# A change to a kernel

A Trainium2 kernel in Tile for eight cores. Each change is traced through the code before it is run; then its result is given, and at the end why.

## The inputs

From the reference program:

~~~python
D_MODEL = 1024
BATCH = 1
SEQ = 256
DEPTH = 2
MEM_LEN = 256
HEAD_DIM = D_MODEL // 16
H_NA = 6
H_DIL = 6
H_MEM = 4
W_NA = H_NA * HEAD_DIM
W_DIL = H_DIL * HEAD_DIM
W_MEM = H_MEM * HEAD_DIM
MIX_WIDTH = W_NA + W_DIL + W_MEM
IN_WIDTH = 3 * W_NA + 3 * W_DIL + W_MEM
GRID_W = 64
NA_KH = 8
NA_KW = 16
NA_QROWS = 2
RPB_H = 2 * NA_KH - 1
RPB_W = 2 * NA_KW - 1
DIL_CFG = ((128, 1), (512, 4), (2048, 16))
DIL_QBLOCK = 128
ROPE_THETA = 10000.0
D_FF = 2816
N_EXPERTS = 8
TOP_K = 2
D_FF_EXPERT = 3584
MOE_BLOCK = 256
N_DENSE = (DEPTH + 1) // 2
N_MOE = DEPTH // 2
RMS_EPS = 1e-6
NEG_INF = -1e30
kernel_name = "hybrid_na_dilated_mem_moe_encoder"
_drawn_inputs = setup_float32
def setup_float32(seed: int = 0) -> dict:
    key = jax.random.key(0)
    ks = jax.random.split(key, 24)
    f32 = jnp.float32
    def nrm(k, shape, scale):
        return jax.random.normal(k, shape, f32) * scale
    def gain(k, shape):
        return 1.0 + 0.05 * jax.random.normal(k, shape, f32)
    return {
        "x": nrm(ks[0], (BATCH, SEQ, D_MODEL), 1.0),
        "mem": nrm(ks[1], (BATCH, MEM_LEN, D_MODEL), 1.0),
        "g_attn": gain(ks[2], (DEPTH, D_MODEL)),
        "w_in": nrm(ks[3], (DEPTH, D_MODEL, IN_WIDTH), D_MODEL ** -0.5),
        "g_qk_na": gain(ks[4], (DEPTH, 2, HEAD_DIM)),
        "rpb_na": nrm(ks[5], (DEPTH, H_NA, RPB_H, RPB_W), 0.1),
        "g_qk_dil": gain(ks[6], (DEPTH, 2, HEAD_DIM)),
        "g_mem": gain(ks[7], (DEPTH, D_MODEL)),
        "w_mem_kv": nrm(ks[8], (DEPTH, D_MODEL, 2 * W_MEM), D_MODEL ** -0.5),
        "g_qk_mem": gain(ks[9], (DEPTH, 2, HEAD_DIM)),
        "g_out": gain(ks[10], (DEPTH, MIX_WIDTH)),
        "w_out": nrm(ks[11], (DEPTH, MIX_WIDTH, D_MODEL), MIX_WIDTH ** -0.5),
        "g_ffn": gain(ks[12], (DEPTH, D_MODEL)),
        "w_gate_dense": nrm(ks[13], (N_DENSE, D_MODEL, D_FF), D_MODEL ** -0.5),
        "w_up_dense": nrm(ks[14], (N_DENSE, D_MODEL, D_FF), D_MODEL ** -0.5),
        "w_down_dense": nrm(ks[15], (N_DENSE, D_FF, D_MODEL), D_FF ** -0.5),
        "w_router": nrm(ks[16], (N_MOE, D_MODEL, N_EXPERTS), D_MODEL ** -0.5),
        "w_gate_moe": nrm(ks[17], (N_MOE, N_EXPERTS, D_MODEL, D_FF_EXPERT), D_MODEL ** -0.5),
        "w_up_moe": nrm(ks[18], (N_MOE, N_EXPERTS, D_MODEL, D_FF_EXPERT), D_MODEL ** -0.5),
        "w_down_moe": nrm(ks[19], (N_MOE, N_EXPERTS, D_FF_EXPERT, D_MODEL), D_FF_EXPERT ** -0.5),
    }
def setup_float32(seed=0):
    import zlib
    import numpy as np
    out = dict(_drawn_inputs(seed))
    spreads = {}
    factors = {}
    for name, (base, spread) in spreads.items():
        noise = np.random.default_rng([zlib.crc32(name.encode()), seed]).standard_normal(out[name].shape)
        drawn = base * np.exp(spread * noise) if base else spread * noise
        out[name] = __import__('jax').numpy.asarray(drawn.astype(out[name].dtype))
    for name, factor in factors.items():
        out[name] = (out[name] * factor).astype(out[name].dtype)
    return out
def setup_inputs():
    return {k: jnp.asarray(v).astype(jnp.bfloat16) for k, v in setup_float32(0).items()}
~~~

## The kernel

This version passes the check below. Parts that the changes do not touch are left out, as marked.

~~~python
import numpy as np
import ml_dtypes
import concourse.bass as bass
from concourse import mybir
A = mybir.AluOpType
AF = mybir.ActivationFunctionType
AX = mybir.AxisListType
BF = mybir.dt.bfloat16
F32 = mybir.dt.float32
I32 = mybir.dt.int32
U32 = mybir.dt.uint32
ALL = ("core_a", "core_b", "hbm")
EPS = 1e-6
def input_shard_spec():
    return {
        "w_out": (None, None, ALL),
        "w_gate_dense": (None, None, ALL),
        "w_up_dense": (None, None, ALL),
        "w_down_dense": (None, ALL, None),
        "w_router": (None, ALL, None),
        "w_gate_moe": (None, None, None, ALL),
        "w_up_moe": (None, None, None, ALL),
        "w_down_moe": (None, None, ALL, None),
    }
def _tables():
    bf = ml_dtypes.bfloat16
    p = np.arange(128)
    ident = np.eye(128)
# ... lines 29 to 39 left out
    rope = np.zeros((3, 128, 512), np.float32)
# ... lines 41 to 44 left out
    NEG = -1e30
# ... lines 46 to 65 left out
    flg = np.zeros((8, 128, 4), np.float32)
# ... lines 67 to 70 left out
def kernel(tc, ins, outs):
    nc = tc.nc
    pe, act, dve, pool, sp = nc.tensor, nc.scalar, nc.vector, nc.gpsimd, nc.sync
# ... lines 74 to 79 left out
    pid = nc.partition_id()
    slot = (pid * 11) // 64
    typ = (pid * 11) // 32
    qoff = pid * 128 + typ * 768
    koff = nc.s_assert_within(qoff - slot * 1152 + 384, 384, 2048)
    moff = nc.s_assert_within((pid - typ * 3) * 128 * slot, 0, 128)
# ... lines 86 to 91 left out
    cur = {}
    def ps():
        return cur["pp"].tile([128, 512], F32, name="ps")
    def ct(shape, dt, name):
        return cp.tile(shape, dt, name=name)
    hist = []
    SYNC = mybir.DependencyInfo(mybir.DependencyClass.Sync, mybir.DependencyReason.DATA)
    def stream(out, in_, depth=2, cond=None):
        r = sp.dma_start(out=out, in_=in_) if cond is None else sp.dma_start(out=out, in_=in_, cond=cond)
        r = getattr(r, "ins", r)
        if depth and len(hist) >= depth:
            tc.add_manual_dep(r, hist[-depth].name, SYNC, reason="bounded number of weight loads in flight")
        hist.append(r)
    NOSYNC = mybir.DependencyInfo(mybir.DependencyClass.NoSync, mybir.DependencyReason.DATA)
    def table(name, after=None):
        r = act.preload_act_table_set(name)
        if after is not None:
            tc.add_manual_dep(getattr(r, "ins", r), getattr(after, "ins", after).name, NOSYNC, reason="table switch point")
        return r
    wgu, wd, wh = {}, {}, {}
    def alloc_w(e, pl, off=None):
        kw = lambda o: {} if off is None else {"offset": off + o}
        wgu[e] = pl.tile([128, 8, 896], BF, name=f"wgu{e}", **kw(0))
        wd[e] = pl.tile([128, 3, 1024], BF, name=f"wd{e}", **kw(14336))
    def load_w(e):
        g = ins["w_gate_moe"][0, e].rearrange("(k p) f -> p k f", p=128)
        u = ins["w_up_moe"][0, e].rearrange("(k p) f -> p k f", p=128)
        a = 448 * (e % 2)
        stream(wgu[e][:, :, a:a + 448], g)
        stream(wgu[e][:, :, 448 - a:896 - a], u)
        b = 64 * (1 - e % 2)
        stream(wd[e][:], ins["w_down_moe"][0, e, b:b + 384].rearrange("(k p) d -> p k d", p=128))
        if e % 2 == 0:
            stream(wh[e][64:128], ins["w_down_moe"][0, e, 0:64], depth=3)
            stream(wh[e][0:64], ins["w_down_moe"][0, e + 1, 384:448], depth=3)
    cst = ct([128, 640], BF, "cst")
    ident, flip, tri, blk, swp = (cst[:, i * 128:(i + 1) * 128] for i in range(5))
    identf = ct([128, 128], F32, "identf")
    onesf = ct([128, 128], F32, "onesf")
    onesb = ct([128, 128], BF, "onesb")
    epsb = ct([128, 128], BF, "epsb")
    bufA_ = ct([128, 8, 130], F32, "bufA")
    bufB_ = ct([128, 8, 130], F32, "bufB")
    KV1_ = ct([128, 2, 8, 130], F32, "KV1")
    bufA, bufB, KV1 = (b[:].bitcast(BF) for b in (bufA_, bufB_, KV1_))
    bufC = bufA[:, :, 0:256]
    KV1r = KV1.rearrange("p s k f -> p (s k f)").rearrange("p (r f) -> p r f", r=8)[:, :, 0:512]
    e6s = ct([128, 8, 18], F32, "e6s")
    xall = ct([128, 8, 768], BF, "xall")
    h3 = ct([128, 2, 128], F32, "h3")
    hT3 = ct([128, 256], F32, "hT3")
    wrg = ct([128, 8], F32, "wrg")
    gown = ct([128, 8], F32, "gown")
    epst = ct([128, 1], F32, "epst")
    eps1 = ct([128, 1], F32, "eps1")
    def rsqrt(o, i, scale):
        act.activation(o, i, AF.Ln, bias=eps1[:, 0:1], scale=scale)
        return act.activation(o, o, AF.Exp, scale=-0.5)
    for e in (0, 2, 4):
        wh[e] = wh[e + 1] = wp.tile([128, 1024], BF, name=f"wh{e}")
# ... lines 152 to 154 left out
    OA, OB, OC = 0, 22656, 22656 + 23552
    ov = lambda shape, dt, name, off: ovp.tile(shape, dt, name=name, offset=off)
    gfr = ct([128, 128], BF, "gfr")
    warm = ct([128, 512], BF, "warm")
    def warmup(n):
        w = ps()
        for _ in range(n):
            pe.matmul(w[:], lhsT=warm[:, 0:128], rhs=warm[:], start=True, stop=True)
    with tc.collective(replica_groups=[list(range(8))],
                       shared_outs=[bufA_[:], bufB_[:], KV1_[:], e6s[:], xall[:, :, 0:512]], sems=9) as cc:
        sems = list(cc.sems)
        def gather(i, dst, src):
            cc.remote_dma_broadcast_einops(dst, src, remote_sem=sems[i], repeat="R p f -> S p R f")
            cc.wait_inc(sems[i], 16, acquire=[dst])
        def alltoall(i, dst, src):
            cc.remote_dma_broadcast_einops(dst, src, remote_sem=sems[i], rearrange="R p S f -> S p R f")
            cc.wait_inc(sems[i], 16, acquire=[dst])
        with tc.sbuf_pool(name="early", bufs=1) as ep, tc.tile_pool(name="psum", bufs=8, space=bass.MemoryType.PSUM) as cur["pp"]:
            def et(shape, dt, name):
                return ep.tile(shape, dt, name=name)
            dve.memset(warm[:], 0.0)
            dve.memset(epst[:], 64 * EPS * EPS)
            dve.memset(eps1[:], EPS)
            warmup(8)
            table("natural_log_exp_and_others")
            xn = ov([128, 2, 2, 1024], BF, "xn", OA)
            KV0 = ov([128, 2, 8, 260], BF, "KV0", OA + 8192)
            WS = [ov([128, 8, 3, 128], BF, "WS0", OA + 16512), ov([128, 8, 3, 128], BF, "WS1", OC)]
            Wgu = ov([128, 8, 2, 352], BF, "Wgu", OB)
            Wdd = ov([128, 3, 1024], BF, "Wdd", OB + 11264)
            Wo = [ov([128, 8, 128], BF, "Wo0", OB + 17408), ov([128, 8, 128], BF, "Wo1", OC + 6144)]
            msgC = ov([128, 8, 2, 128], BF, "msgC", OB + 19456)
            bias = ov([128, 2, 2, 256], BF, "bias", OC + 8192)
            rp = ov([128, 2, 2, 2, 256], BF, "rp", OC + 10240)
            B2 = ov([128, 2, 2, 2, 256], BF, "B2", OC + 14336)
            ra = [ov([128, 2, 2, 256], BF, f"ra{l}", OC + 18432 + 2048 * l) for l in range(2)]
            act.dma_start(out=cst[:], in_=cst_d[:, :])
            for t in range(2):
                (act if t else sp).dma_start(out=xn[:, 0, t], in_=x[0, t * 128:(t + 1) * 128, :])
            grow = et([64, 128], BF, "grow")
            for i, n in enumerate(("g_attn", "g_mem", "g_ffn", "g_out")):
                act.dma_start(out=grow[16 * i:16 * i + 16], in_=ins[n].rearrange("l (k p) -> (l k) p", p=128))
            pool.memset(xn[:, 1], 0.0)
            wi = ins["w_in"].rearrange("l (k p) c -> l p k c", p=128)
            wm = ins["w_mem_kv"].rearrange("l (k p) c -> l p k c", p=128)
            def load_attn(l, depth):
                if l == 0:
                    stream(xn[:, 1], mem[0].rearrange("(t p) d -> p t d", p=128), depth, cond=pid >= 6)
                stream(WS[l][:, :, 0, :], wi[l, :, :, bass.ds(qoff, 128)], depth)
                for i in range(2):
                    stream(WS[l][:, :, 1 + i, :], wm[l, :, :, bass.ds(moff + 256 * i, 128)], depth, cond=pid >= 6)
                    stream(WS[l][:, :, 1 + i, :], wi[l, :, :, bass.ds(koff + 384 * i, 128)], depth, cond=pid < 6)
            load_attn(0, 0)
            grq = et([12, 128], BF, "grq")
            for i, n in enumerate(("g_qk_na", "g_qk_dil", "g_qk_mem")):
                pool.dma_start(out=grq[4 * i:4 * i + 4, 0:64], in_=ins[n].rearrange("l i d -> (l i) d"))
                pool.dma_start(out=grq[4 * i:4 * i + 4, 64:128], in_=ins[n].rearrange("l i d -> (l i) d"))
            sel = et([12, 4], BF, "sel")
            pool.dma_start(out=sel[:], in_=sel_d[bass.ds(typ, 1), :, :].rearrange("a p f -> (a p) f"))
            flg = et([128, 4], F32, "flg")
            pool.dma_start(out=flg[:], in_=flg_d[bass.ds(pid, 1), :, :].rearrange("a p f -> (a p) f"))
            rope = et([128, 512], BF, "rope")
# ... lines 217 to 219 left out
            hoff = nc.s_assert_within(pid - typ * 3, 0, 2) * 930
            def load_rpb(l):
                for r in range(4):
                    for hh in range(2):
                        base = rpv[bass.ds(hoff + (l * 2790 + hh * 465 + (7 - r) * 31 + 15 - 63), 1)]
                        src = bass.AP(tensor=base.tensor, offset=base.offset, ap=[[1, 64], [31, 4], [1, 64]])
                        pool.dma_start(out=rp[(r % 2) * 64:(r % 2) * 64 + 64, l, r // 2, hh, :].rearrange("p (a b) -> p a b", a=4), in_=src)
# ... lines 227 to 246 left out
            SS = [et([128, 2, 2], F32, f"SS{l}") for l in range(2)]
            gT = et([128, 64], F32, "gT")
            def transposes(s):
                pts = []
                for k4 in range(0, 8, 4):
                    pt = ps()
                    ptb = pt[:].bitcast(BF).rearrange("p (k t c) -> p k t c", k=4, t=2)
                    for k in range(4):
                        for t in range(2):
                            pe.transpose(ptb[:, k, t, :], xn[:, s, t, (k4 + k) * 128:(k4 + k + 1) * 128], ident)
                    pts.append(pt)
                return pts
            def evac(pts, s, l):
                dst = (KV0, KV1)[l]
                for k in range(8):
                    src = pts[k // 4][:].bitcast(BF)[:, (k % 4) * 256:(k % 4 + 1) * 256]
                    c = 16 * s + l * 8 + k
                    if k % 2:
                        act.activation(dst[:, s, k, 0:256], src, AF.Copy, scale=gT[:, c:c + 1])
                    else:
                        dve.tensor_scalar(dst[:, s, k, 0:256], src, gT[:, c:c + 1], None, A.mult)
# ... lines 268 to 281 left out
            pool.tensor_copy(xresf[:], xres[:])
            for s_ in range(2):
                for t in range(2):
                    act.activation(sq[:], xn[:, s_, t, :], AF.Square, accum_out=SS[0][:, s_, t:t + 1])
            def rope_tables(l):
                for i in range(2):
                    dve.tensor_scalar(ra[l][:, :, i, :], rope[:].rearrange("p (a t) -> p a t", a=2), gqk[:, l * 2 + i:l * 2 + i + 1], None, A.mult)
            def bias_tables(l):
                for hh in range(2):
                    dve.scalar_tensor_tensor(B2[:, l, :, hh, :], rp[:, l, :, hh, :], flg[:, 1:2], bias[:, 1], A.mult, A.add)
            rope_tables(0)
            vz = et([128, 2, 384], BF, "vz")
            pool.memset(vz[:], 0.0)
            def transposed_msg(h, msg, gcol):
                st = msg[:, 256:260].bitcast(F32)
                scr = et([128, 2, 128], BF, "scr_msg")
                pt = ps()
                for t in range(2):
                    pe.transpose(pt[:, t * 128:(t + 1) * 128], h[:, t, :], identf[:])
                    act.activation(scr[:, t], h[:, t, :], AF.Square, accum_out=st[:, t:t + 1])
                dve.tensor_scalar(msg[:, 0:256], pt[:, 0:256], gcol, None, A.mult)
                return pt
            def stats_sum(buf, n):
                return buf[:, :, 256:260].bitcast(F32).rearrange("p r t -> p t r")
            def attention(l, KV, eidx):
                Ssel = et([128, 2], F32, f"Ssel{l}")
# ... lines 308 to 310 left out
                for i in range(2):
                    pj = ps()
                    for k in range(8):
                        rhs = KV[:, 0, k, 0:256] if i == 0 else KV[:, bass.ds(slot, 1), k, 0:256].rearrange("p a f -> p (a f)")
                        pe.matmul(pj[:, 0:256], lhsT=WS[l][:, k, i, :], rhs=rhs, start=(k == 0), stop=(k == 7))
                    pps.append(pj)
                qks = []
                t1 = et([128, 2, 256], BF, "t1")
# ... lines 319 to 325 left out
                for i in range(2):
# ... lines 327 to 336 left out
                    pe.matmul(pr2[:, 0:256], lhsT=swp, rhs=t2[:, i], start=False, stop=True)
                    act.activation(Rq[:, i], pr[:, 256:512], AF.Ln, bias=epst[:, 0:1])
                    act.activation(Rq[:, i], Rq[:, i], AF.Exp, scale=-0.5)
                    dve.tensor_tensor(qk[:, i * 256:(i + 1) * 256], pr2[:, 0:256], Rq[:, i], A.mult)
                bias_tables(l)
                pv = ps()
                rv = et([128, 2], F32, "rv")
                rsqrt(rv[:], Ssel[:], 1 / 1024)
                for t in range(2):
                    for k in range(8):
                        pe.matmul(pv[:, t * 128:(t + 1) * 128], lhsT=KV[:, bass.ds(slot, 1), k, t * 128:(t + 1) * 128].rearrange("p a f -> p (a f)"), rhs=WS[l][:, k, 2, :], start=(k == 0), stop=(k == 7))
                for t in range(2):
                    act.activation(vz[:, t].rearrange("p (h s) -> p h s", s=192)[:, :, 0:64], pv[:, t * 128:(t + 1) * 128].rearrange("p (h s) -> p h s", h=2), AF.Copy, scale=rv[:, t:t + 1])
                psc = [ps() for _ in range(2)]
                for hh in range(2):
                    for t in range(2):
# ... lines 353 to 355 left out
                for t in range(2):
                    for hh in range(2):
                        o = psc[hh][:, t * 256:(t + 1) * 256]
                        hs = slice(hh * 64, hh * 64 + 64)
                        pe.matmul(o, lhsT=qk[hs, t * 128:(t + 1) * 128], rhs=qk[hs, 256:512], start=False, stop=(t == 1))
                PT = et([128, 2, 2, 2, 128], BF, "PT")
                for hh in range(2):
                    mx = et([128, 2], F32, f"mx{hh}")
                    ls = et([128, 2], F32, f"ls{hh}")
                    P = et([128, 2, 256], BF, f"P{hh}")
                    dve.tensor_reduce(mx[:], psc[hh][:].rearrange("p (t k) -> p t k", t=2), AX.X, A.max, negate=True)
# ... lines 367 to 386 left out
                act.activation(sqo[:], po[:, 0:256], AF.Square)
                pst = ps()
                for t in range(2):
                    pe.matmul(pst[:, t:t + 1], lhsT=sqo[:, t * 128:(t + 1) * 128], rhs=onesb[:, 0:1], start=True, stop=True)
                dve.tensor_scalar(msg[:, 256:260].bitcast(F32), pst[:, 0:2], flg[:, 0:1], None, A.mult)
                gather(eidx, bufA_[:], msg_[:])
                if l == 0:
                    dve.tensor_scalar(wrg[:], wr[:], gown[:, 2:3], None, A.mult)
                    dve.tensor_copy(SS[1][:, 1], SS[0][:, 1])
                    evac(transposes(1), 1, 1)
                    load_rpb(1)
                    rope_tables(1)
                warmup(8)
                st = bufA[:, :, 256:260].bitcast(F32)
                gs = et([128, 2, 3], F32, "gs")
                dve.tensor_reduce(gs[:, :, 0:2], st[:, 0:6].rearrange("p (g r) t -> p t g r", r=3), AX.X, A.add)
                dve.tensor_tensor(gs[:, :, 2], st[:, 6, :], st[:, 7, :], A.add)
                rsqrt(gs[:].rearrange("p t g -> p (t g)"), gs[:].rearrange("p t g -> p (t g)"), 1.0)
# ... lines 405 to 415 left out
            alloc_w(3, ovp, OA)
            load_w(3)
            msgB_ = et([128, 130], F32, "msgB")
            msgB = msgB_[:].bitcast(BF)
            transposed_msg(h1, msgB, gown[:, 0:1])
            gather(1, bufB_[:], msgB_[:])
            warmup(10)
            sB = et([128, 2], F32, "sB")
            dve.tensor_reduce(sB[:], stats_sum(bufB, 8), AX.X, A.add)
            table("silu_and_others", after=rsqrt(sB[:], sB[:], 1 / 1024))
            dgf = et([128, 2, 128], F32, "dgf")
            prb = ps()
# ... lines 428 to 430 left out
                pe.matmul(prb[:, t * 128:(t + 1) * 128], lhsT=onesf[:], rhs=dgf[:, t], start=True, stop=True)
            RB = et([128, 256], F32, "RB")
            dve.tensor_copy(RB[:], prb[:, 0:256])
            aT = et([128, 3, 256], BF, "aT")
            for m in range(3):
                n = 128 if m < 2 else 96
                pgu = ps()
                for i in range(2):
                    for k in range(8):
                        pe.matmul(pgu[0:n, i * 256:(i + 1) * 256], lhsT=Wgu[:, k, i, m * 128:m * 128 + n], rhs=bufB[:, k, 0:256], start=(k == 0), stop=(k == 7))
                gg = et([128, 256], F32, f"gg")
                dve.tensor_tensor(gg[0:n], pgu[0:n, 0:256], RB[0:n], A.mult)
                sg = et([128, 256], BF, f"sg{m}")
                last = act.activation(sg[0:n], gg[0:n], AF.Silu)
# ... lines 445 to 469 left out
            warmup(10)
            dve.tensor_reduce(SS[1][:, 0], stats_sum(KV1[:, 0], 8), AX.X, A.add)
            attention(1, KV1, 4)
            alloc_w(5, ovp, OC)
            load_w(5)
            mE = ct([128, 2, 9], F32, "mE")
            pt = ps()
            scr = et([128, 2, 128], BF, "scr_msg")
            for t in range(2):
                pe.transpose(pt[:, t * 128:(t + 1) * 128], h3[:, t, :], identf[:])
                act.activation(scr[:, t], h3[:, t, :], AF.Square, accum_out=mE[:, t, 8:9])
            dve.tensor_copy(hT3[:], pt[:, 0:256])
            pl = ps()
            for t in range(2):
                pe.matmul(pl[:, t * 8:(t + 1) * 8], lhsT=hT3[:, t * 128:(t + 1) * 128], rhs=wrg[:], start=True, stop=True)
            dve.tensor_copy(mE[:, :, 0:8], pl[:, 0:16].rearrange("p (t e) -> p t e", t=2))
            gather(5, e6s[:], mE[:].rearrange("p t j -> p (t j)"))
        with tc.sbuf_pool(name="moe", bufs=1) as mp, tc.tile_pool(name="psg", bufs=1, space=bass.MemoryType.PSUM) as pg4, tc.tile_pool(name="psm", bufs=4, space=bass.MemoryType.PSUM) as cur["pp"]:
            pgs = [pg4.tile([128, 512], F32, name=f"pgu{i}") for i in range(4)]
            for p_ in pgs:
                dve.memset(p_[:], 0.0)
            def mt(shape, dt, name):
                return mp.tile(shape, dt, name=name)
            L = mt([128, 2, 9], F32, "L")
            dve.tensor_reduce(L[:].rearrange("p t j -> p (t j)"), e6s[:].rearrange("p r j -> p j r"), AX.X, A.add)
            rr = mt([128, 2], F32, "rr")
            rsqrt(rr[:], L[:, :, 8], 1 / 1024)
            io8 = mt([128, 8], F32, "io8")
            pool.iota(io8[:], pattern=[[1, 8]], base=0, channel_multiplier=0, allow_small_or_imprecise_dtypes=True)
            io512 = mt([128, 512], F32, "io512")
            pool.iota(io512[:], pattern=[[1, 512]], base=0, channel_multiplier=0, allow_small_or_imprecise_dtypes=True)
            m8 = mt([128, 2, 8], F32, "m8")
            i8 = mt([128, 2, 8], U32, "i8")
            idx = mt([128, 2, 2], F32, "idx")
            M = mt([128, 2, 2, 8], BF, "M")
            MS = mt([128, 2, 8], BF, "MS")
            XS = mt([128, 2, 8], BF, "XS")
            X1 = mt([128, 2, 8], BF, "X1")
            for t in range(2):
                dve.max(m8[:, t], L[:, t, 0:8])
                dve.max_index(i8[:, t], m8[:, t], L[:, t, 0:8])
            dve.tensor_copy(idx[:], i8[:, :, 0:2])
            for t in range(2):
                for j in range(2):
                    dve.tensor_scalar(M[:, t, j], io8[:], idx[:, t, j:j + 1], None, A.is_equal)
                dve.tensor_tensor(MS[:, t], M[:, t, 0], M[:, t, 1], A.add)
                dve.tensor_scalar(X1[:, t], io8[:], idx[:, t, 0:1], None, A.is_gt)
                dve.scalar_tensor_tensor(XS[:, t], io8[:], idx[:, t, 1:2], X1[:, t], A.is_gt, A.add)
            pp1 = ps()
            for t in range(2):
                o = pp1[:, t * 8:(t + 1) * 8]
# ... lines 521 to 540 left out
            S = mt([128, 2, 2, 512], BF, "S")
            for t in range(2):
                for j in range(2):
                    dve.tensor_scalar(S[:, t, j], io512[:], pos[:, t, j:j + 1], None, A.is_equal)
            un = mt([128, 2, 128], BF, "un")
            for t in range(2):
                dve.scalar_tensor_tensor(un[:, t], h3[:, t], rr[:, t:t + 1], gfr[:], A.mult, A.mult)
            px = ps()
            for n, (t, j) in enumerate(((0, 0), (0, 1), (1, 0), (1, 1))):
                pe.matmul(px[:], lhsT=un[:, t], rhs=S[:, t, j], start=(n == 0), stop=(n == 3))
            mX = mt([128, 512], BF, "mX")
            dve.tensor_copy(mX[:], px[:])
            gather(6, xall[:, :, 0:512], mX[:])
            warmup(12)
            pool.memset(xall[:, :, 512:768], 0.0)
            ge = mt([128, 2], F32, "ge")
            g2 = mt([128, 2], F32, "g2")
# ... lines 558 to 564 left out
            SG = mt([128, 2, 512], BF, "SG")
            SGT = mt([128, 2, 4, 128], BF, "SGT")
            def scatter_matrix():
                for t in range(2):
                    dve.tensor_scalar(SG[:, t], S[:, t, 0], g1[:, t:t + 1], None, A.mult)
                    dve.scalar_tensor_tensor(SG[:, t], S[:, t, 1], g2[:, t:t + 1], SG[:, t], A.mult, A.add)
                    pt = ps()
                    for s in range(4):
                        pe.transpose(pt[:].bitcast(BF)[:, s * 128:(s + 1) * 128], SG[:, t, s * 128:(s + 1) * 128], ident)
                    dve.tensor_copy(SGT[:, t].rearrange("p s q -> p (s q)"), pt[:].bitcast(BF)[:, 0:512])
            WHY = "a count of tokens per expert, 256 at most and 512 in all"
            starts = {}
            B = lambda v, lo, hi: nc.s_assert_within(v, lo, hi, skip_runtime_bounds_check_because=WHY)
# ... lines 578 to 599 left out
            SR = lambda eng, a, e: a.shape_from_register(eng.shape_register(e))
            xes = [mt([128, 8, 256], BF, f"xe{i}") for i in range(2)]
            def fetch(e):
                dve.tensor_copy(xes[e % 2][:], xall[:, :, bass.ds(starts[dve, e], 256)])
            def gate_up(e):
                xe, ae = (xes[e % 2] if e else xall[:, :, 0:256]), aes[e % 2]
                H = (slice(0, 64), slice(64, 128))
                where = {}
                for b, pair in enumerate(((0, 3), (1, 4), (2, 5), (6,))):
                    for i, j in enumerate(pair):
                        where[j] = pgs[b][:, i * 256:(i + 1) * 256]
                        for k in range(8):
                            pe.matmul(SR(pe, where[j], e), lhsT=wgu[e][:, k, j * 128:(j + 1) * 128], rhs=SR(pe, xe[:, k, :], e), start=(k == 0), stop=(k == 7))
                even = e % 2 == 0
                for m in range(4):
                    sg = sgs[m % 2]
                    if even:
                        ups, chunks = where[m + 3], ((0,) if m == 0 else (2 * m - 1, 2 * m))
                        gat = lambda c: (where[c // 2], c % 2)
                        part = slice(64, 128) if m == 0 else slice(0, 128)
                    else:
                        ups, chunks = where[m], ((6,) if m == 3 else (2 * m, 2 * m + 1))
                        gat = lambda c: (where[(c + 7) // 2], (c + 1) % 2)
                        part = slice(0, 64) if m == 3 else slice(0, 128)
                    for c in chunks:
                        t_, h_ = gat(c)
                        act.activation(SR(act, sg[H[1 - h_]], e), SR(act, t_[H[h_]], e), AF.Silu)
                    dve.tensor_tensor(ae[part, m], sg[part], ups[part], A.mult)
            def down(e):
                ae = aes[e % 2]
                for d in range(8):
                    if d % 2 == 0:
                        pd = ps()
                    for m in range(4):
                        pe.matmul(SR(pe, pd[:, (d % 2) * 256:(d % 2 + 1) * 256], e), lhsT=(wh[e][:] if m == 3 * (e % 2) else wd[e][:, m - 1 + e % 2])[:, d * 128:(d + 1) * 128], rhs=SR(pe, ae[:, m, :], e), start=(m == 0), stop=(m == 3))
                    if d % 2:
                        eng = act if d % 4 == 1 else dve
                        a, b = (SR(eng, v, 8 + e) for v in (ye[:, d - 1:d + 1], pd[:].rearrange("p (d n) -> p d n", d=2)))
                        if eng is act:
                            act.activation(a, b, AF.Copy)
                        else:
                            dve.tensor_copy(a, b)
                eng = dve if e == 7 else pool
                eng.tensor_copy(yall[:, :, bass.ds(starts[eng, e], 256)], ye)
            fetch(1)
            for e in range(9):
                if e < 8:
                    if e >= 6:
                        wgu[e], wd[e], wh[e] = wgu[e - 6], wd[e - 6], wh[0]
                        load_w(e)
                    gate_up(e)
                    if e + 2 < 8:
                        fetch(e + 2)
                if e == 0:
                    scatter_matrix()
                if e >= 1:
                    down(e - 1)
            alltoall(7, KV1r, yall[:, :, 0:512])
            warmup(16)
            pys = ps()
            for s in range(4):
                for r in range(8):
                    pe.matmul(pys[:, s * 128:(s + 1) * 128], lhsT=KV1r[:, r, s * 128:(s + 1) * 128], rhs=ident, start=(r == 0), stop=(r == 7))
            ys = mt([128, 4, 128], BF, "ys")
            dve.tensor_copy(ys[:].rearrange("p s f -> p (s f)"), pys[:])
            pf = ps()
            for t in range(2):
                for s in range(4):
                    pe.matmul(pf[:, t * 128:(t + 1) * 128], lhsT=SGT[:, t, s, :], rhs=ys[:, s, :], start=(s == 0), stop=(s == 3))
            mF = mt([128, 256], BF, "mF")
            dve.tensor_tensor(mF[:], pf[:, 0:256], h3[:].rearrange("p t f -> p (t f)"), A.add)
            gather(8, bufC, mF[:])
            for t in range(2):
                (sp if t == 0 else act).dma_start(out=out[0, t * 128:(t + 1) * 128, :].rearrange("p (r c) -> p r c", r=8), in_=bufC[:, :, t * 128:(t + 1) * 128])
    es.close()
~~~

## The check

Each version is built for the chip and then run in the instruction-level simulator with its race detector on. The run must end, and the outputs must be finite and agree with the reference within bounds. A version can fail by a data race, a semaphore race, a deadlock, NaN or inf, wrong values, a read of memory that it has not written, or a refusal by the build. The simulator fills memory that was never written with NaN and refuses most reads of bytes that still belong to an earlier tile. Tile gives a tile its slot at its first write; tiles of one tag take their slots in the order in which the code first writes them, while other ready work may be reordered; a deadlock over slots is found when the kernel is built. The race detector takes semaphore waits and drains, with what follows from them, as order. Queue order serves between TensorE's matmuls and transposes, except in the row-tile case below; on another engine it does not order a compute instruction's write after an earlier compute instruction's read, whatever the distance. It also counts as data races, when nothing orders them, two engines on one PSUM bank and 32-partition quadrant, reads included; two matmuls from different row tiles of one tiling mode into one bank and quadrant; and two Pool instructions in which different Q7 cores both read or both write the same 16 partitions, the cores being counted from each operand's start partition. A wait on an engine's compute instruction covers its earlier compute instructions. Most reads of SBUF or PSUM bytes last written under another tensor's name are refused, padding included.

## Change 1, to the kernel above

~~~diff
--- before.py
+++ after.py
@@ -96,13 +96,18 @@
         return cp.tile(shape, dt, name=name)
     hist = []
     SYNC = mybir.DependencyInfo(mybir.DependencyClass.Sync, mybir.DependencyReason.DATA)
-    def stream(out, in_, depth=2, cond=None):
+    def stream(out, in_, depth=2, cond=None, gate=None):
         r = sp.dma_start(out=out, in_=in_) if cond is None else sp.dma_start(out=out, in_=in_, cond=cond)
         r = getattr(r, "ins", r)
         if depth and len(hist) >= depth:
             tc.add_manual_dep(r, hist[-depth].name, SYNC, reason="bounded number of weight loads in flight")
+        if gate is not None:
+            tc.add_manual_dep(r, getattr(gate, "ins", gate).name, SYNC, reason="load held back behind an exchange")
         hist.append(r)
+        return r
     NOSYNC = mybir.DependencyInfo(mybir.DependencyClass.NoSync, mybir.DependencyReason.DATA)
+    def pin(inst, after):
+        tc.add_manual_dep(getattr(inst, "ins", inst), getattr(after, "ins", after).name, NOSYNC, reason="issue order")
     def table(name, after=None):
         r = act.preload_act_table_set(name)
         if after is not None:
@@ -113,17 +118,21 @@
         kw = lambda o: {} if off is None else {"offset": off + o}
         wgu[e] = pl.tile([128, 8, 896], BF, name=f"wgu{e}", **kw(0))
         wd[e] = pl.tile([128, 3, 1024], BF, name=f"wd{e}", **kw(14336))
-    def load_w(e):
+    def load_gu(e, gate=None):
         g = ins["w_gate_moe"][0, e].rearrange("(k p) f -> p k f", p=128)
         u = ins["w_up_moe"][0, e].rearrange("(k p) f -> p k f", p=128)
         a = 448 * (e % 2)
-        stream(wgu[e][:, :, a:a + 448], g)
+        stream(wgu[e][:, :, a:a + 448], g, gate=gate)
         stream(wgu[e][:, :, 448 - a:896 - a], u)
+    def load_d(e):
         b = 64 * (1 - e % 2)
         stream(wd[e][:], ins["w_down_moe"][0, e, b:b + 384].rearrange("(k p) d -> p k d", p=128))
         if e % 2 == 0:
             stream(wh[e][64:128], ins["w_down_moe"][0, e, 0:64], depth=3)
             stream(wh[e][0:64], ins["w_down_moe"][0, e + 1, 384:448], depth=3)
+    def load_w(e, gate=None):
+        load_gu(e, gate)
+        load_d(e)
     cst = ct([128, 640], BF, "cst")
     ident, flip, tri, blk, swp = (cst[:, i * 128:(i + 1) * 128] for i in range(5))
     identf = ct([128, 128], F32, "identf")
@@ -157,7 +166,7 @@
     gfr = ct([128, 128], BF, "gfr")
     warm = ct([128, 512], BF, "warm")
     def warmup(n):
-        w = ps()
+        w = cur["warm"]
         for _ in range(n):
             pe.matmul(w[:], lhsT=warm[:, 0:128], rhs=warm[:], start=True, stop=True)
     with tc.collective(replica_groups=[list(range(8))],
@@ -169,14 +178,14 @@
         def alltoall(i, dst, src):
             cc.remote_dma_broadcast_einops(dst, src, remote_sem=sems[i], rearrange="R p S f -> S p R f")
             cc.wait_inc(sems[i], 16, acquire=[dst])
-        with tc.sbuf_pool(name="early", bufs=1) as ep, tc.tile_pool(name="psum", bufs=8, space=bass.MemoryType.PSUM) as cur["pp"]:
+        with tc.sbuf_pool(name="early", bufs=1) as ep, tc.tile_pool(name="psum", bufs=7, space=bass.MemoryType.PSUM) as cur["pp"], tc.tile_pool(name="psw", bufs=1, space=bass.MemoryType.PSUM) as pwp:
+            cur["warm"] = pwp.tile([128, 512], F32, name="warmps")
             def et(shape, dt, name):
                 return ep.tile(shape, dt, name=name)
             dve.memset(warm[:], 0.0)
             dve.memset(epst[:], 64 * EPS * EPS)
             dve.memset(eps1[:], EPS)
             warmup(8)
-            table("natural_log_exp_and_others")
             xn = ov([128, 2, 2, 1024], BF, "xn", OA)
             KV0 = ov([128, 2, 8, 260], BF, "KV0", OA + 8192)
             WS = [ov([128, 8, 3, 128], BF, "WS0", OA + 16512), ov([128, 8, 3, 128], BF, "WS1", OC)]
@@ -190,25 +199,26 @@
             ra = [ov([128, 2, 2, 256], BF, f"ra{l}", OC + 18432 + 2048 * l) for l in range(2)]
             act.dma_start(out=cst[:], in_=cst_d[:, :])
             for t in range(2):
-                (act if t else sp).dma_start(out=xn[:, 0, t], in_=x[0, t * 128:(t + 1) * 128, :])
+                act.dma_start(out=xn[:, 0, t], in_=x[0, t * 128:(t + 1) * 128, :])
+            table("natural_log_exp_and_others")
             grow = et([64, 128], BF, "grow")
             for i, n in enumerate(("g_attn", "g_mem", "g_ffn", "g_out")):
-                act.dma_start(out=grow[16 * i:16 * i + 16], in_=ins[n].rearrange("l (k p) -> (l k) p", p=128))
-            pool.memset(xn[:, 1], 0.0)
+                pool.dma_start(out=grow[16 * i:16 * i + 16], in_=ins[n].rearrange("l (k p) -> (l k) p", p=128))
+            dve.memset(xn[:, 1].rearrange("p t d -> p (t d)").bitcast(F32), 0.0)
             wi = ins["w_in"].rearrange("l (k p) c -> l p k c", p=128)
             wm = ins["w_mem_kv"].rearrange("l (k p) c -> l p k c", p=128)
             def load_attn(l, depth):
+                stream(WS[l][:, :, 0, :], wi[l, :, :, bass.ds(qoff, 128)], depth)
                 if l == 0:
                     stream(xn[:, 1], mem[0].rearrange("(t p) d -> p t d", p=128), depth, cond=pid >= 6)
-                stream(WS[l][:, :, 0, :], wi[l, :, :, bass.ds(qoff, 128)], depth)
+                a = [stream(WS[l][:, :, 1 + i, :], wm[l, :, :, bass.ds(moff + 256 * i, 128)], depth, cond=pid >= 6) for i in range(2)]
+                b = [stream(WS[l][:, :, 1 + i, :], wi[l, :, :, bass.ds(koff + 384 * i, 128)], 0, cond=pid < 6) for i in range(2)]
                 for i in range(2):
-                    stream(WS[l][:, :, 1 + i, :], wm[l, :, :, bass.ds(moff + 256 * i, 128)], depth, cond=pid >= 6)
-                    stream(WS[l][:, :, 1 + i, :], wi[l, :, :, bass.ds(koff + 384 * i, 128)], depth, cond=pid < 6)
+                    tc.declare_no_dep(b[i], a[i], reason="the two conditions exclude each other")
             load_attn(0, 0)
             grq = et([12, 128], BF, "grq")
             for i, n in enumerate(("g_qk_na", "g_qk_dil", "g_qk_mem")):
-                pool.dma_start(out=grq[4 * i:4 * i + 4, 0:64], in_=ins[n].rearrange("l i d -> (l i) d"))
-                pool.dma_start(out=grq[4 * i:4 * i + 4, 64:128], in_=ins[n].rearrange("l i d -> (l i) d"))
+                pool.dma_start(out=grq[4 * i:4 * i + 4].rearrange("p (a d) -> p a d", a=2), in_=ins[n].rearrange("l i d -> (l i) d").unsqueeze(1).broadcast_to([4, 2, 64]))
             sel = et([12, 4], BF, "sel")
             pool.dma_start(out=sel[:], in_=sel_d[bass.ds(typ, 1), :, :].rearrange("a p f -> (a p) f"))
             flg = et([128, 4], F32, "flg")
@@ -283,12 +293,16 @@
             for s_ in range(2):
                 for t in range(2):
                     act.activation(sq[:], xn[:, s_, t, :], AF.Square, accum_out=SS[0][:, s_, t:t + 1])
-            def rope_tables(l):
+            def rope_tables(l, after=None):
                 for i in range(2):
-                    dve.tensor_scalar(ra[l][:, :, i, :], rope[:].rearrange("p (a t) -> p a t", a=2), gqk[:, l * 2 + i:l * 2 + i + 1], None, A.mult)
-            def bias_tables(l):
+                    r = dve.tensor_scalar(ra[l][:, :, i, :], rope[:].rearrange("p (a t) -> p a t", a=2), gqk[:, l * 2 + i:l * 2 + i + 1], None, A.mult)
+                    if after is not None:
+                        pin(r, after)
+            def bias_tables(l, after=None):
                 for hh in range(2):
-                    dve.scalar_tensor_tensor(B2[:, l, :, hh, :], rp[:, l, :, hh, :], flg[:, 1:2], bias[:, 1], A.mult, A.add)
+                    r = dve.scalar_tensor_tensor(B2[:, l, :, hh, :], rp[:, l, :, hh, :], flg[:, 1:2], bias[:, 1], A.mult, A.add)
+                    if after is not None:
+                        pin(r, after)
             rope_tables(0)
             vz = et([128, 2, 384], BF, "vz")
             pool.memset(vz[:], 0.0)
@@ -299,8 +313,7 @@
                 for t in range(2):
                     pe.transpose(pt[:, t * 128:(t + 1) * 128], h[:, t, :], identf[:])
                     act.activation(scr[:, t], h[:, t, :], AF.Square, accum_out=st[:, t:t + 1])
-                dve.tensor_scalar(msg[:, 0:256], pt[:, 0:256], gcol, None, A.mult)
-                return pt
+                return dve.tensor_scalar(msg[:, 0:256], pt[:, 0:256], gcol, None, A.mult)
             def stats_sum(buf, n):
                 return buf[:, :, 256:260].bitcast(F32).rearrange("p r t -> p t r")
             def attention(l, KV, eidx):
@@ -338,7 +351,8 @@
                     act.activation(Rq[:, i], pr[:, 256:512], AF.Ln, bias=epst[:, 0:1])
                     act.activation(Rq[:, i], Rq[:, i], AF.Exp, scale=-0.5)
                     dve.tensor_tensor(qk[:, i * 256:(i + 1) * 256], pr2[:, 0:256], Rq[:, i], A.mult)
-                bias_tables(l)
+                if l == 0:
+                    bias_tables(0)
                 pv = ps()
                 rv = et([128, 2], F32, "rv")
                 rsqrt(rv[:], Ssel[:], 1 / 1024)
@@ -358,6 +372,7 @@
                         o = psc[hh][:, t * 256:(t + 1) * 256]
                         hs = slice(hh * 64, hh * 64 + 64)
                         pe.matmul(o, lhsT=qk[hs, t * 128:(t + 1) * 128], rhs=qk[hs, 256:512], start=False, stop=(t == 1))
+                warmup(6)
                 PT = et([128, 2, 2, 2, 128], BF, "PT")
                 for hh in range(2):
                     mx = et([128, 2], F32, f"mx{hh}")
@@ -388,15 +403,15 @@
                 pst = ps()
                 for t in range(2):
                     pe.matmul(pst[:, t:t + 1], lhsT=sqo[:, t * 128:(t + 1) * 128], rhs=onesb[:, 0:1], start=True, stop=True)
-                dve.tensor_scalar(msg[:, 256:260].bitcast(F32), pst[:, 0:2], flg[:, 0:1], None, A.mult)
+                lastmsg = dve.tensor_scalar(msg[:, 256:260].bitcast(F32), pst[:, 0:2], flg[:, 0:1], None, A.mult)
                 gather(eidx, bufA_[:], msg_[:])
                 if l == 0:
                     dve.tensor_scalar(wrg[:], wr[:], gown[:, 2:3], None, A.mult)
                     dve.tensor_copy(SS[1][:, 1], SS[0][:, 1])
                     evac(transposes(1), 1, 1)
                     load_rpb(1)
-                    rope_tables(1)
-                warmup(8)
+                    rope_tables(1, lastmsg)
+                warmup(6)
                 st = bufA[:, :, 256:260].bitcast(F32)
                 gs = et([128, 2, 3], F32, "gs")
                 dve.tensor_reduce(gs[:, :, 0:2], st[:, 0:6].rearrange("p (g r) t -> p t g r", r=3), AX.X, A.add)
@@ -417,9 +432,19 @@
             load_w(3)
             msgB_ = et([128, 130], F32, "msgB")
             msgB = msgB_[:].bitcast(BF)
-            transposed_msg(h1, msgB, gown[:, 0:1])
+            lastB = transposed_msg(h1, msgB, gown[:, 0:1])
             gather(1, bufB_[:], msgB_[:])
-            warmup(10)
+            bias_tables(1, lastB)
+            warmup(12)
+            aT = et([128, 3, 256], BF, "aT")
+            def dense_gu(m):
+                n = 128 if m < 2 else 96
+                pgu = ps()
+                for i in range(2):
+                    for k in range(8):
+                        pe.matmul(pgu[0:n, i * 256:(i + 1) * 256], lhsT=Wgu[:, k, i, m * 128:m * 128 + n], rhs=bufB[:, k, 0:256], start=(k == 0), stop=(k == 7))
+                return n, pgu
+            first = dense_gu(0)
             sB = et([128, 2], F32, "sB")
             dve.tensor_reduce(sB[:], stats_sum(bufB, 8), AX.X, A.add)
             table("silu_and_others", after=rsqrt(sB[:], sB[:], 1 / 1024))
@@ -431,13 +456,8 @@
                 pe.matmul(prb[:, t * 128:(t + 1) * 128], lhsT=onesf[:], rhs=dgf[:, t], start=True, stop=True)
             RB = et([128, 256], F32, "RB")
             dve.tensor_copy(RB[:], prb[:, 0:256])
-            aT = et([128, 3, 256], BF, "aT")
             for m in range(3):
-                n = 128 if m < 2 else 96
-                pgu = ps()
-                for i in range(2):
-                    for k in range(8):
-                        pe.matmul(pgu[0:n, i * 256:(i + 1) * 256], lhsT=Wgu[:, k, i, m * 128:m * 128 + n], rhs=bufB[:, k, 0:256], start=(k == 0), stop=(k == 7))
+                n, pgu = first if m == 0 else dense_gu(m)
                 gg = et([128, 256], F32, f"gg")
                 dve.tensor_tensor(gg[0:n], pgu[0:n, 0:256], RB[0:n], A.mult)
                 sg = et([128, 256], BF, f"sg{m}")
@@ -471,7 +491,6 @@
             dve.tensor_reduce(SS[1][:, 0], stats_sum(KV1[:, 0], 8), AX.X, A.add)
             attention(1, KV1, 4)
             alloc_w(5, ovp, OC)
-            load_w(5)
             mE = ct([128, 2, 9], F32, "mE")
             pt = ps()
             scr = et([128, 2, 128], BF, "scr_msg")
@@ -482,21 +501,29 @@
             pl = ps()
             for t in range(2):
                 pe.matmul(pl[:, t * 8:(t + 1) * 8], lhsT=hT3[:, t * 128:(t + 1) * 128], rhs=wrg[:], start=True, stop=True)
-            dve.tensor_copy(mE[:, :, 0:8], pl[:, 0:16].rearrange("p (t e) -> p t e", t=2))
+            lastE = dve.tensor_copy(mE[:, :, 0:8], pl[:, 0:16].rearrange("p (t e) -> p t e", t=2))
+            load_w(5, lastE)
             gather(5, e6s[:], mE[:].rearrange("p t j -> p (t j)"))
         with tc.sbuf_pool(name="moe", bufs=1) as mp, tc.tile_pool(name="psg", bufs=1, space=bass.MemoryType.PSUM) as pg4, tc.tile_pool(name="psm", bufs=4, space=bass.MemoryType.PSUM) as cur["pp"]:
             pgs = [pg4.tile([128, 512], F32, name=f"pgu{i}") for i in range(4)]
             for p_ in pgs:
                 dve.memset(p_[:], 0.0)
+            cur["warm"] = pgs[3]
             def mt(shape, dt, name):
                 return mp.tile(shape, dt, name=name)
+            hg = mt([128, 2, 128], F32, "hg")
+            for t in range(2):
+                pool.tensor_tensor(hg[:, t], h3[:, t], gfr[:], A.mult)
             L = mt([128, 2, 9], F32, "L")
             dve.tensor_reduce(L[:].rearrange("p t j -> p (t j)"), e6s[:].rearrange("p r j -> p j r"), AX.X, A.add)
             rr = mt([128, 2], F32, "rr")
             rsqrt(rr[:], L[:, :, 8], 1 / 1024)
+            un = mt([128, 2, 128], BF, "un")
+            for t in range(2):
+                act.activation(un[:, t], hg[:, t], AF.Copy, scale=rr[:, t:t + 1])
             io8 = mt([128, 8], F32, "io8")
             pool.iota(io8[:], pattern=[[1, 8]], base=0, channel_multiplier=0, allow_small_or_imprecise_dtypes=True)
-            io512 = mt([128, 512], F32, "io512")
+            io512 = mt([128, 512], mybir.dt.int16, "io512")
             pool.iota(io512[:], pattern=[[1, 512]], base=0, channel_multiplier=0, allow_small_or_imprecise_dtypes=True)
             m8 = mt([128, 2, 8], F32, "m8")
             i8 = mt([128, 2, 8], U32, "i8")
@@ -504,17 +531,17 @@
             M = mt([128, 2, 2, 8], BF, "M")
             MS = mt([128, 2, 8], BF, "MS")
             XS = mt([128, 2, 8], BF, "XS")
-            X1 = mt([128, 2, 8], BF, "X1")
+            X2 = mt([128, 2, 2, 8], BF, "X2")
             for t in range(2):
                 dve.max(m8[:, t], L[:, t, 0:8])
                 dve.max_index(i8[:, t], m8[:, t], L[:, t, 0:8])
             dve.tensor_copy(idx[:], i8[:, :, 0:2])
-            for t in range(2):
-                for j in range(2):
-                    dve.tensor_scalar(M[:, t, j], io8[:], idx[:, t, j:j + 1], None, A.is_equal)
-                dve.tensor_tensor(MS[:, t], M[:, t, 0], M[:, t, 1], A.add)
-                dve.tensor_scalar(X1[:, t], io8[:], idx[:, t, 0:1], None, A.is_gt)
-                dve.scalar_tensor_tensor(XS[:, t], io8[:], idx[:, t, 1:2], X1[:, t], A.is_gt, A.add)
+            io4 = io8[:].unsqueeze(1).unsqueeze(1).broadcast_to([128, 2, 2, 8])
+            ix4 = idx[:].unsqueeze(3).broadcast_to([128, 2, 2, 8])
+            dve.tensor_tensor(M[:], io4, ix4, A.is_equal)
+            dve.tensor_tensor(X2[:], io4, ix4, A.is_gt)
+            dve.tensor_tensor(MS[:], M[:, :, 0], M[:, :, 1], A.add)
+            dve.tensor_tensor(XS[:], X2[:, :, 0], X2[:, :, 1], A.add)
             pp1 = ps()
             for t in range(2):
                 o = pp1[:, t * 8:(t + 1) * 8]
@@ -542,14 +569,12 @@
             for t in range(2):
                 for j in range(2):
                     dve.tensor_scalar(S[:, t, j], io512[:], pos[:, t, j:j + 1], None, A.is_equal)
-            un = mt([128, 2, 128], BF, "un")
-            for t in range(2):
-                dve.scalar_tensor_tensor(un[:, t], h3[:, t], rr[:, t:t + 1], gfr[:], A.mult, A.mult)
             px = ps()
             for n, (t, j) in enumerate(((0, 0), (0, 1), (1, 0), (1, 1))):
                 pe.matmul(px[:], lhsT=un[:, t], rhs=S[:, t, j], start=(n == 0), stop=(n == 3))
             mX = mt([128, 512], BF, "mX")
-            dve.tensor_copy(mX[:], px[:])
+            dve.tensor_copy(mX[:, 0:288], px[:, 0:288])
+            act.activation(mX[:, 288:512], px[:, 288:512], AF.Copy)
             gather(6, xall[:, :, 0:512], mX[:])
             warmup(12)
             pool.memset(xall[:, :, 512:768], 0.0)
@@ -644,31 +669,38 @@
             fetch(1)
             for e in range(9):
                 if e < 8:
-                    if e >= 6:
-                        wgu[e], wd[e], wh[e] = wgu[e - 6], wd[e - 6], wh[0]
-                        load_w(e)
                     gate_up(e)
                     if e + 2 < 8:
                         fetch(e + 2)
-                if e == 0:
+                if e == 1:
                     scatter_matrix()
                 if e >= 1:
                     down(e - 1)
+                if e == 2:
+                    for n in (6, 7):
+                        wgu[n], wd[n], wh[n] = wgu[n - 6], wd[n - 6], wh[0]
+                    load_gu(6)
+                    load_gu(7)
+                    load_d(6)
+                    load_d(7)
             alltoall(7, KV1r, yall[:, :, 0:512])
             warmup(16)
-            pys = ps()
-            for s in range(4):
+            ys = mt([128, 4, 128], BF, "ys")
+            pfs = [ps() for _ in range(2)]
+            for s_ in range(4):
+                pys = pgs[s_ % 2]
                 for r in range(8):
-                    pe.matmul(pys[:, s * 128:(s + 1) * 128], lhsT=KV1r[:, r, s * 128:(s + 1) * 128], rhs=ident, start=(r == 0), stop=(r == 7))
-            ys = mt([128, 4, 128], BF, "ys")
-            dve.tensor_copy(ys[:].rearrange("p s f -> p (s f)"), pys[:])
-            pf = ps()
-            for t in range(2):
-                for s in range(4):
-                    pe.matmul(pf[:, t * 128:(t + 1) * 128], lhsT=SGT[:, t, s, :], rhs=ys[:, s, :], start=(s == 0), stop=(s == 3))
+                    pe.matmul(pys[:, 0:128], lhsT=KV1r[:, r, s_ * 128:(s_ + 1) * 128], rhs=ident, start=(r == 0), stop=(r == 7))
+                dve.tensor_copy(ys[:, s_], pys[:, 0:128])
+            for s_ in range(4):
+                for t in range(2):
+                    pe.matmul(pfs[t][:, 0:128], lhsT=SGT[:, t, s_, :], rhs=ys[:, s_, :], start=(s_ == 0), stop=(s_ == 3))
             mF = mt([128, 256], BF, "mF")
-            dve.tensor_tensor(mF[:], pf[:, 0:256], h3[:].rearrange("p t f -> p (t f)"), A.add)
-            gather(8, bufC, mF[:])
-            for t in range(2):
-                (sp if t == 0 else act).dma_start(out=out[0, t * 128:(t + 1) * 128, :].rearrange("p (r c) -> p r c", r=8), in_=bufC[:, :, t * 128:(t + 1) * 128])
+            for t in range(2):
+                dve.tensor_tensor(mF[:, t * 128:(t + 1) * 128], pfs[t][:, 0:128], h3[:, t], A.add)
+            bufO = bufA_[:].rearrange("p r f -> p (r f)").bitcast(BF)[:, 0:2048].rearrange("p (t r f) -> p t r f", t=2, r=8)
+            cc.remote_dma_broadcast_einops(bufO, mF[:].rearrange("p (t f) -> p t f", t=2), remote_sem=sems[8], repeat="R p t f -> S p t R f")
+            cc.wait_inc(sems[8], 16, acquire=[bufA_[:]])
+            for t in range(2):
+                (sp if t == 0 else act).dma_start(out=out[0, t * 128:(t + 1) * 128, :], in_=bufO[:, t].rearrange("p r f -> p (r f)"))
     es.close()
~~~

### Trace

1. Hunks in order.
   - `stream` gains `gate` and returns the instruction; `pin` adds a NoSync edge.
   - `load_w` splits into `load_gu` and `load_d`.
   - `warmup` writes `cur["warm"]`. The early PSUM pool falls from 8 to 7, plus one `warmps` bank.
   - The first table preload and some start DMAs move; `grow` goes to the Pool queue; the `xn[:, 1]` memset goes to DVE as F32.
   - `load_attn` splits into lists `a`, `b` with `declare_no_dep`. `grq` uses a broadcast source.
   - `rope_tables(1)` and `bias_tables(1)` are pinned and `bias_tables(1)` is moved; `transposed_msg` returns the DVE write.
   - `dense_gu(0)` precedes `sB`; `load_w(5)` is gated.
   - MoE: `hg`, `un` on ACT, int16 `io512`, `X2`, split `mX`, `scatter_matrix` at e=1, loads 6 and 7 at e=2.
   - The tail uses `pgs`, `pfs` and a `bufO` view.

2. Warm bank. Early banks are 7 + 1 = 8, each `[128, 512]` F32 being 2 KiB. `warm` is zeroed by `dve.memset(warm[:], 0.0)` before `warmup(8)`. All writers are full-array TensorE matmuls with `start=True`, and nothing reads the bank. In MoE the banks are 4 + 4, and the warm tile is `pgs[3]`, memset before use. `warmup(12)` writes 0·0 = 0, so columns outside a register shape stay finite. `warmup(16)` follows `gate_up(7)`'s reads of `pgs[3]`, a dependency on the same tile.

3. Do seven `ps` slots lock? In `attention` the printed order is `pj0, pj1`, the rotary tiles, `pv`, `psc0, psc1`, later `po, pst`. With two rotary tiles per trip, `psc0` is eighth and needs a slot freed by one of the seven before it, such as `pj0`, consumed by earlier-written code. `first = dense_gu(0)` holds one tile while `prb` is written; two live tiles fit in seven. No release shown needs a later first write. Lines left out allocate some of these tiles.

4. Conditional loads. For core 6, `cond=pid >= 6` transfers list `a`; list `b` is skipped; for core 0 the reverse. Both name `WS[l][:, :, 1 + i, :]`, and `tc.declare_no_dep(b[i], a[i], ...)` drops the edge. Can both write? The conditions exclude each other, so only one moves data on any core. Can a matmul on core 6 read before `a` lands? Both writes are traced before the reader, and the declaration names only the pair `b[i], a[i]`, leaving the reader's edges unnamed. If the history kept only the last writer, core 6 would be exposed; the code does not show that. Some risk remains here. For l=1, `b` has depth 0 but is in `hist`, which only alters throttling.

5. Other start operands. The memset covers 2·1024 bf16 = 1024 F32 words at the same bytes, before the conditional `mem` stream. `grq[4i:4i+4]` becomes `[4, 2, 64]`, and the source broadcast `[4, 2, 64]` matches. The Trainium skill's DMA page permits a source to repeat, and the destination names each element once. `grow` is bf16 to bf16, legal on the Pool queue.

6. Pins. `rope_tables(1, lastmsg)` and `bias_tables(1, lastB)` both follow their anchors in code and share DVE. `B2[:, 1]` is written after gather 1 and read in `attention(1, KV1, 4)` later. `rp[:, 1]` comes from `load_rpb(1)` in attention 0. The OC region is retaken only by `alloc_w(5, ovp, OC)` after attention 1. `alloc_w(3, ovp, OA)` ends at 14336 + 6144 = 20480, below 22656. The order holds.

7. Gate of `load_w(5, lastE)`. SP waits for a DVE copy of `pl`, which needs `h3` and attention 1. Nothing in that chain waits on wgu5, whose first reader is `gate_up(5)`. No cycle appears.

8. Loads at e=2. The order is `gate_up(2)`, `fetch(4)`, `down(1)`, then `load_gu(6), load_gu(7), load_d(6), load_d(7)`. Last readers: `wgu[0]` at e=0, `wgu[1]` at e=1, `wd[0]` in down(0), `wd[1]` and `wh[0]` in down(1). All are traced earlier. Middle trips use `wh[2]` and `wh[4]`. `load_d(6)` fills both halves: 64:128 from expert 6 rows 0:64, and 0:64 from expert 7 rows 384:448. `load_d(7)` with b=0 takes rows 0:384. The aliases are set before `gate_up(6)`. Each dependency target is an earlier stream, so none points forward.

9. Routing operands. `io4` is `[128, 2, 2, 8]` with zero steps and `ix4[t, j, :] = idx[t, j]`; three free dims fit the three-dimensional tensor patterns. `X2[:, :, 0] + X2[:, :, 1]` equals the earlier sum of two `is_gt` results; `MS` likewise. `io512` in int16 holds 0..511 exactly; the Trainium skill's VectorE page says integers convert to fp32, exact below 2^24, so `is_equal` is unchanged.

10. `hg` is a Pool product of SBUF tensors; `un` scales it by `rr`, giving h3·gfr·rr as before. The Copy with a `[128, 1]` scale is the form `evac` uses. `mX` is 0:288 by DVE and 288:512 by ACT, disjoint and complete. Is the shared `px` bank a conflict? The Trainium skill's PSUM page counts reads against reads, but Tile serializes two engines on one bank of a tensor, which closes it.

11. `scatter_matrix` at e=1 still precedes the `SGT` reads at the tail, and its two `pt` tiles pass through four slots with immediate copies. MoE space: `hg` adds 1024, `io512` drops 1024, `X2` adds 32: almost flat.

12. Tail. `pys = pgs[s_ % 2]`: s=0 writes bank 0, s=2 rewrites it after DVE's copy of s=0, a dependency on the same tile. Each eight-matmul group opens with `start=(r == 0)` and closes before reuse. `pfs[0]` and `pfs[1]` are separate banks, so interleaved groups do not clear each other's bits.

13. `bufO`: 8·130 F32 = 1040 words = 2080 bf16; 0:2048 splits as 2·8·128. Sender R fills `[:, t, R, :]`, so row t holds columns R·128 + f, and the out DMA is `[128, 1024]` on both sides. The view now covers statistics bytes of rows 0 to 6. Could a peer overwrite them early? Those feed `gs` and the layer-1 result, hence `h3`, gather 5, and the exchanges every peer must receive before its send 8. `acquire=[bufA_[:]]` covers every byte read, under the same tensor name.

14. Forecast: no fault is established on any schedule. The riskiest new access is the `WS` read on cores 6 and 7 after the dropped edge; the exclusive conditions and the declaration naming only the pair close the write side, and the reader's own edges are expected to cover the load. Second is the rearranged exchange 8, closed by the whole-`bufA_` acquire. A pass is expected.

Verdict before the run: it passes the check (chance of passing: 77 in 100).

### Result

The version failed with a data race.

~~~text
concourse.bass_interp.WorkerRaceCondition: Worker process crashed during simulation: 7 (exit code 1), 8 (exit code 1)
Worker 7 raised bass_rust.RaceCondition: Single-core race (core 6)
READ(WS0_241) without proper synchronization with prior op WRITE(WS0_241) that updates DMAHW5_88 to 16, but this READ only waited on DMAHW5_88 >= 0. The prior op is SDMA packets on HWDGE queue of SP (qSPDynamicHW) engines 0,1,2,3,4,5,6,7,8,9,10,11,12,13,14,15 (#2 on engine 0).
Prior Instruction I-265 :  SP DMACopy out=[dt.bfloat16@WS0_241_set+128:[[3072, 128], [384, 8], [1, 128]], R64[SP_bcreg0_lo:SP_bcreg0_hi]] in=[dt.bfloat16@w_mem_kv_set:R[SP_tmp_3772][[512, 128], [65536, 8], [1, 128]], R64[SP_bcreg0_lo:SP_bcreg0_hi]] queue=qSPDynamicHW mode=Copy oob_is_err=False cce_op=AluOpType.bypass single_packet=False ant_dge_precooked=True  update:S[DMAHW5_88]+=16 layer=timed_kernel
Current Instruction I-2650 :  PE Ldweights wait:S[DMAHW7_88]>=16 in=[dt.bfloat16@WS0_241_set+128:[[3072, 128], [1, 128]]] tile_size=(128, 128) tile_position=(0, 0)  layer=timed_kernel
Prior Instruction Traceback:
File "kernel.py", line 218, in kernel
load_attn(0, 0)
File "kernel.py", line 214, in load_attn
a = [stream(WS[l][:, :, 1 + i, :], wm[l, :, :, bass.ds(moff + 256 * i, 128)], depth, cond=pid >= 6) for i in range(2)]
File "kernel.py", line 100, in stream
r = sp.dma_start(out=out, in_=in_) if cond is None else sp.dma_start(out=out, in_=in_, cond=cond)
Current Instruction Traceback:
File "kernel.py", line 430, in kernel
h1 = attention(0, KV0[:], 0)
File "kernel.py", line 328, in attention
pe.matmul(pj[:, 0:256], lhsT=WS[l][:, k, i, 
~~~

## Trying a fix

Step 4 found it: on core 6, Ldweights I-2650 waits only for DMAHW7_88 >= 16, while list `a`'s write of `WS0_241` (I-265) counts on DMAHW5_88. `tc.declare_no_dep(b[i], a[i], ...)` cut that link for both layers; deleting it restores the chain through list `b`.

~~~diff
--- before.py
+++ after.py
@@ -214,6 +214,4 @@
                 a = [stream(WS[l][:, :, 1 + i, :], wm[l, :, :, bass.ds(moff + 256 * i, 128)], depth, cond=pid >= 6) for i in range(2)]
                 b = [stream(WS[l][:, :, 1 + i, :], wi[l, :, :, bass.ds(koff + 384 * i, 128)], 0, cond=pid < 6) for i in range(2)]
-                for i in range(2):
-                    tc.declare_no_dep(b[i], a[i], reason="the two conditions exclude each other")
             load_attn(0, 0)
             grq = et([12, 128], BF, "grq")
~~~

Each `b[i]` again waits for `a[i]` on the same bytes before it counts, skipped or not, as in the passing version, so the reader's wait on `b[i]` covers both. Both lists keep their new order, and no edge points forward, so a deadlock is unlikely; no memory is added. The risk is a later fault hidden by this early stop: the gated loads, the e == 2 loads or the `bufO` exchange. Their traced order looks sound. Chance of passing: 80 in 100.

The patched version passed the check.

The run confirms that restoring the order of `b[i]` after `a[i]` removes the race; the patched version was not run on a chip. The patch cures the fault with more order than needed: the exclusive loads need no wait between them, and that overlap is given up. An edge from the `pj` matmuls with `i == 1` and the `pv` matmuls to `a` could keep it. "Step 4 found it" overstates: it left the exposure conditional. The other hunks passed only together.

## Why change 1 failed

A reader is ordered after a load if it waits on that load, or on something that itself waited for it; in change 1 the read of `WS0` on core 6 did neither. In the kernel before, the same two conditional writes stood without the declaration: `b` was ordered after `a`, and a wait on `b` covered both.

A chip could be harmed too: the DMA page of the Trainium skill says only the full completion count shows that data has landed. Cores 6 and 7 could read stale weights.

The trace in hindsight. Step 4 reached the exact place and left it. It wrote that the declaration "names only the pair `b[i], a[i]`, leaving the reader's edges unnamed", and added that if the history kept only the last writer, core 6 would be exposed. Step 14 then assumed the opposite: "the reader's own edges are expected to cover the load".

The printed code gave the doubt, and the message settles it: both writes cover the whole slice, so the later one can stand in front of the earlier in the history, and no printed line adds an edge from a matmul to `a[i]`.

The exclusive conditions close only the write against write question. They also make `b` the skipped load on cores 6 and 7, so once the edge is dropped its wait says nothing about the data read there.

To carry over. Where a declared non-dependency separates two writes to the same bytes, check that every later reader waits on each write whose data it may read, directly or through something that itself waited for that write, since waiting on the last one alone no longer covers the earlier one where the last one is a skipped load, as here.
